# A change to a kernel

A Trainium2 kernel in raw Bass. Each change is traced through the code before it is run; then its result is given, and at the end why.

## The inputs

From the reference program:

~~~python
D_MODEL = 1024
BATCH = 1
SEQ = 512
DEPTH = 2
GRID_W = 64
CTX_LEN = 256
HEAD_DIM = 64
NA_HEADS = 4
NA_ROWS = 8
NA_COLS = 16
MLA_HEADS = 4
MLA_Q_LORA = 256
MLA_KV_LORA = 192
MLA_NOPE = 64
MLA_ROPE = 32
MLA_V = 64
SG_GROUPS = 4
SG_CHUNK = 128
SG_WIDTH = 256
GQA_HEADS = 4
GQA_KV_HEADS = 2
N_BRANCH = 4
BRANCH_WIDTH = 256
FFN_DIM = 2816
CONV_WIDTH = 3
Q_BLOCK = 128
ROPE_THETA = 10000.0
EPS = 1e-6
NEG_INF = -1e30
NA_IN = 3 * NA_HEADS * HEAD_DIM
MLA_IN = MLA_Q_LORA + MLA_KV_LORA + MLA_ROPE
SG_IN = 2 * SG_WIDTH
GQA_IN = (GQA_HEADS + 2 * GQA_KV_HEADS) * HEAD_DIM
IN_WIDTH = NA_IN + MLA_IN + SG_IN + GQA_IN
kernel_name = "hybrid_natten_mla_gmlp_gqa_diffusion_block"
~~~

The reference program's inputs, by name, type and shape:

~~~text
x: float32 [1, 512, 1024]
c: float32 [1, 1024]
ctx: float32 [1, 256, 1024]
c_ctx: float32 [1024]
w_ada: float32 [2, 1024, 6144]
b_ada: float32 [2, 6144]
w_in: float32 [2, 1024, 2272]
na_q_norm: float32 [2, 64]
na_k_norm: float32 [2, 64]
na_rpb: float32 [2, 4, 15, 31]
mla_cq_norm: float32 [2, 256]
mla_ckv_norm: float32 [2, 192]
mla_w_uq: float32 [2, 256, 384]
mla_w_ukv: float32 [2, 192, 512]
mla_q_norm: float32 [2, 96]
mla_k_norm: float32 [2, 96]
sg_v_norm: float32 [2, 256]
sg_w_s: float32 [2, 4, 128, 128]
sg_b_s: float32 [2, 4, 128]
gqa_q_norm: float32 [2, 64]
gqa_k_norm: float32 [2, 64]
w_branch: float32 [2, 4, 256, 1024]
w_gate: float32 [2, 4, 1024, 1024]
b_gate: float32 [2, 4, 1024]
w_out: float32 [2, 1024, 1024]
w_up: float32 [2, 1024, 5632]
conv_w: float32 [2, 3, 5632]
conv_b: float32 [2, 5632]
w_down: float32 [2, 2816, 1024]
~~~

## The kernel

This version passes the check below. Parts that the changes do not touch are left out, as marked.

~~~python
from contextlib import ExitStack
import concourse.bass as bass
from concourse import mybir
F32 = mybir.dt.float32
F32R = mybir.dt.float32r
ALU = mybir.AluOpType
ACT = mybir.ActivationFunctionType
AX = mybir.AxisListType
P = 128
D = 1024
KT = D // P
SEQ, CTX = 512, 256
T = SEQ + CTX
DEPTH = 2
# ... lines 15 to 20 left out
BW = KT * P
MLA_K = 96
EPS = 1e-6
NAW = 896
NA_WIN = ((0, 256, 0), (0, 384, 256), (128, 384, 256), (256, 256, 640))
IN_BLOCKS = (0, 1, 14, 2, 3, 12, 13, 5, 8, 9, 10, 11, 4, 6, 7, 4, 19, 15, 16, 17, 18, 20, 5)
V_NV, V_SU0, V_TOK, V_SU1, V_MV = 10, 16, 17, 21, 22
B_IN, B_IN_STORED = len(IN_BLOCKS), 21
B_MERGE = KT * (NBR + 1)
MERGE_HEAD = (1, 2, 0, 3, 4, 5)
B_LAYER = B_IN + B_MERGE + KT + 2 * FFN_T + KT * len(GROUPS)
B_LAYER_STORED = B_LAYER - B_IN + B_IN_STORED
N_BLOCKS = DEPTH * B_LAYER
ADA_T = 6 * KT
# ... lines 35 to 37 left out
N_PAR = C_CB + 2 * FFN_T
M_ONE, M_256, M_192, M_64, M_MLA, M_ID = range(6)
SH1, SC1, G1, SH2, SC2, G2 = (KT * i for i in range(6))
PH_ADA, PH_NORM1, PH_IN, PH_MERGE, PH_OUT, PH_NORM2, PH_FFN = range(7)
PHASES = PH_FFN + 2 * len(GROUPS)
ROT_MLA = [(i // 16) * 16 + (i + 8) % 16 for i in range(32)]
# ... lines 44 to 50 stand in the diff
scores s_cross s_tab s_top s_max s_exp s_rinv s_tr s_pt s_pu s_pv s_out s_mul s_hi s_lo
sg_u sg_act sg_sq sg_y0 sg_step sg_vn sg_mix sg_add sg_o sg_hi sg_lo
br_copy gate_sig gate_mul gate_add y_hi y_lo out_add
up_lin up_tap up_conv up_act up_mul up_hi up_lo down_add""".split()
class Base:
# ... lines 56 to 59 left out
    def advance(self, **counts):
        for name, n in counts.items():
            self.v[name] = self.v.get(name, 0) + n
# ... lines 63 to 66 left out
def segs(w):
    return [(0, SEQ), (SEQ, CTX)] if w == T else [(0, SEQ)]
def halves(w):
    return [(SEQ, CTX), (0, SEQ)] if w == T else [(0, SEQ // 2), (SEQ // 2, SEQ // 2)]
def stream(s0):
    return 1 if s0 >= SEQ else 0
class Unit:
    def __init__(self, kind, pair, heads, q0, keys, table):
        self.kind, self.pair, self.heads, self.q0, self.keys, self.table = kind, pair, heads, q0, keys, table
# ... lines 76 to 157 left out
def in_counts(l):
    its = items(l)
    n_rope = sum(i.rope is not None for i in its)
    return dict(sq=sum(len(i.src) for i in its), ss=len(its), y0=len(its), y_sq=len(its), newton=2 * len(its),
# ... lines 162 to 165 left out
def att_counts(l):
    us = units(l)
    n, g, tables = len(us), groups_before(us, len(us)), sum(x.table is not None for x in us)
# ... lines 169 to 177 stand in the diff
                    gate_add=(NBR - 1) * KT, y_hi=KT, y_lo=KT)
def up_counts(w, n):
    return dict(up_lin=2 * n, up_tap=(2 * len(segs(w)) - 1) * 2 * n, up_conv=2 * n, up_act=n, up_mul=n, up_hi=n,
                up_lo=n)
def hybrid_backbone_kernel(nc, x_in, cc_in, cb_in, w_ada, w_mod, w_all, par, sg_gain, sg_ws, sg_bs, bias_na, mask_na,
# ... lines 183 to 185 left out
    with es:
        def sb(name, shape, dt=F32):
            return es.enter_context(nc.sbuf_tensor(name, shape, dt))
        def sem(name):
            return es.enter_context(nc.semaphore(name))
        XY = sb("XY", [P, KT * T])
        H_hi, H_lo = sb("H_hi", [P, KT, T], F32R), sb("H_lo", [P, KT, T], F32R)
# ... lines 193 to 195 left out
        W_st = sb("W_st", [P, 2, BW])
        W_hi, W_lo = sb("W_hi", [P, 2, BW], F32R), sb("W_lo", [P, 2, BW], F32R)
        RA = sb("RA", [P, 7680])
        TM = sb("TM", [P, 5, T])
        PAR, MOD = sb("PAR", [P, N_PAR]), sb("MOD", [P, 2, ADA_T + ADA_1])
        CC, ADAB = sb("CC", [P, KT, 2]), sb("ADAB", [P, DEPTH * ADA_T])
        SGX = sb("SGX", [P, 1024])
        MT = sb("MT", [P, 6, P])
        ROPE = sb("ROPE", [P, 4, SEQ])
        SM = sb("SM", [P, 64])
        PS = es.enter_context(nc.psum_tensor("PS", [P, 4096], F32))
        X3 = XY[:, :].rearrange("p (k t) -> p k t", k=KT)
# ... lines 208 to 212 left out
        PB = [[XY[:, 3840 + T * i:3840 + T * (i + 1)] for i in range(2)], [XY[:, 5376:5376 + T], TM[:, 4, :]]]
        PT = [TMA[:, 2 * T * i:2 * T * (i + 1)] for i in range(2)]
        OUT, OUT_R = XY[:, 3584:3840], XY[:, 3712:3840]
# ... lines 216 to 221 stand in the diff
        MV = XY[:, 0:2 * T].rearrange("p (a b) -> p a b", a=6)
        SU = XY[:, 2 * T:4 * T].rearrange("p (a b) -> p a b", a=2)
# ... lines 224 to 232 left out
        ROPEF = ROPE[:, :, :].rearrange("p a t -> p (a t)")
        SHIFT_W = [RA[:, BW * i:BW * (i + 1)] for i in range(3)]
        SCALE_W, SCALE_P = [RA[:, 3 * BW:4 * BW], RA[:, 4 * BW:5 * BW], ROPEF[:, 0:BW]], ROPEF[:, BW:2 * BW]
        TMF = TM[:, :, :].rearrange("p a t -> p (a t)")
        MOD_W = [RA[:, 4608:4608 + BW], TMF[:, 0:BW]]
        CB = [RA[:, 6656:6656 + BW], RA[:, 5632:5632 + BW]]
        MOD_P, MOD_ACC = TMF[:, BW:2 * BW], TMF[:, 2 * BW:2 * BW + 24]
        BANKS = PS[:, 0:6 * 512].rearrange("p (b n) -> p b n", b=6)
        def pair(i, w=T):
            return PS[:, 1024 * i:1024 * i + w]
        def bank(i):
            return PS[:, 512 * i:512 * i + 512]
        def stat_at(w, h):
            s0, sn = halves(w)[h]
            at = 3072 + s0 if w == T else (2560, 3584)[h]
            return PS[:, at:at + sn]
# ... lines 249 to 252 left out
        EPSB = SM[:, 63:64]
# ... lines 254 to 291 left out
        S = {n: sem(n) for n in SIGNALS}
        w_loaded = [sem("w_loaded0"), sem("w_loaded1")]
        shift_loaded = [sem("shift_loaded0"), sem("shift_loaded1"), sem("shift_loaded2")]
        scale_loaded = [sem("scale_loaded0"), sem("scale_loaded1"), sem("scale_loaded2")]
        x_loaded = [sem("x_loaded%d" % i) for i in range(KT // 2)]
# ... lines 297 to 300 left out
        def wait(eng, name, value):
            if not isinstance(value, int) or value > 0:
                eng.wait_ge(S[name], value)
        def first(i):
            return isinstance(i, int) and i == 0
        def begin(eng, n, *others):
            for o in others:
                wait(eng, "phase_" + o, n)
        def end(eng, me):
            eng.drain().then_inc(S["phase_" + me], 1)
        def repeat(eng, n, body, peel_last=False):
# ... lines 312 to 314 left out
                    body(i, False)
            if peel_last and n > 1:
# ... lines 317 to 345 stand in the diff
                n = len(MERGE_HEAD)
                with sp.Fori(0, (B_LAYER - B_IN - n) // 2) as i:
                    for u in range(n, n + 2):
                        load(i * 2 + (b0 + B_IN + u), (b0 + B_IN + u) % 2,
                             i * 2 + (B_LAYER_STORED * l + B_IN_STORED + u))
            last = KT * (DEPTH * len(GROUPS) - 1) + 2 * (DEPTH - 1)
            for m in range(KT):
                sp.wait_ge(S["down_add"], last + m + 1)
                sp.dma_start(out[:, m, :], X3[:, m, 0:SEQ]).then_inc(S["out_stored"], 16)
            sp.wait_ge(S["out_stored"], 16 * KT)
        @block.gpsimd
        def _(pool):
            done_rope = [0]
            def rotate(l):
                tt = nc.gpsimd.tensor_tensor
                for it in items(l):
# ... lines 362 to 368 left out
                    tt(s, s, ROPE[r0:r1, it.rope + 1, :], ALU.mult).then_inc(S["rope_step"], 1)
                    tt(dl, dl, ROPE[r0:r1, it.rope, :], ALU.mult).then_inc(S["rope_step"], 1)
                    pool.wait_ge(S["rope_step"], n + 2)
                    tt(dl, dl, s, ALU.add).then_inc(S["rope_step"], 1)
            def load_mod(q, j):
                pool.dma_start(MOD_W[q], w_mod[bass.ds(j, 1), :, :].rearrange("a p n -> (a p) n")
# ... lines 375 to 381 left out
                        pool.wait_ge(S["mod_acc"], i * (2 * streams) + (2 * ADA_T * l + streams * (q - 1)))
                        load_mod(q, i * 2 + (ADA_1 + ADA_T * l + q))
# ... lines 384 to 393 stand in the diff
            for l in range(DEPTH):
                p0 = PHASES * l
                wait(pool, "mask_step", NHEAD * l)
                wait(pool, "sg_lo", 2 * l)
                pool.dma_start(SGG, sg_gain[l]).then_inc(S["sg_loaded"], 16)
                pool.dma_start(SGW[:, :, :], sg_ws[l]).then_inc(S["sg_loaded"], 16)
                pool.dma_start(SGB[:, :, :], sg_bs[l]).then_inc(S["sg_loaded"], 16)
                if l:
                    pool.wait_ge(S["down_add"], KT * len(GROUPS) + 2)
                    pool.dma_start(PAR[:, :], par[l]).then_inc(S["par_loaded"], 16)
# ... lines 404 to 407 left out
                pool.wait_ge(S["rope_loaded"], 16)
# ... lines 409 to 411 left out
                pool.dma_start(TAB, bias_na[l]).then_inc(S["bias_loaded"], 16)
                pool.dma_start(MASK, mask_na).then_inc(S["mask_loaded"], 16)
                pool.wait_ge(S["bias_loaded"], 16 * (l + 1))
                pool.wait_ge(S["mask_loaded"], 16 * (l + 1))
                for h in range(NHEAD):
                    nc.gpsimd.tensor_tensor(TAB[:, h, :], TAB[:, h, :], MASK, ALU.add).then_inc(S["mask_step"], 1)
                pool.wait_ge(S["s_pv"], units_done + units_until("gs", l))
                pool.dma_start(CB[0], cb_in[0]).then_inc(cb_loaded[0], 16)
                if l < DEPTH - 1:
                    pool.dma_start(CB[1], cb_in[1]).then_inc(cb_loaded[1], 16)
# ... lines 422 to 427 left out
                pool.dma_start(X3[:, 0:KT - 1, 0:w], x3[:, 0:KT - 1, 0:w]).then_inc(S["x_head"], 16)
                begin(pool, p0 + PH_MERGE + 1, "act", "dve")
                pool.dma_start(X3[:, KT - 1, 0:w], x3[:, KT - 1, 0:w]).then_inc(S["x_reloaded"], 16)
        @block.tensor
        def _(pe):
# ... lines 433 to 435 left out
            def mm(o, lhsT, rhs, start, stop):
                return nc.tensor.matmul(o, lhsT, rhs, start=start, stop=stop)
            def have_block(b):
                pe.wait_ge(S["w_hi"], b + 1)
                pe.wait_ge(S["w_lo"], b + 1)
            def gemm(pi, w, slot, terms):
                n = len(terms)
                for k, (c, r, m, hi, lo) in enumerate(terms):
                    for q, (x, y) in enumerate(((W_hi, hi), (W_hi, lo), (W_lo, hi))):
                        for s0, sn in segs(w):
                            ins = mm(pair(pi)[0:m, s0:s0 + sn], x[0:r, slot, c:c + m], y[0:r, s0:s0 + sn],
                                     k == 0 and q == 0, k == n - 1 and q == 2)
                return ins
            def gemm_k(pi, w, slot, k, n, hi, lo):
                for q, (x, y) in enumerate(((W_hi, hi), (W_hi, lo), (W_lo, hi))):
                    for s0, sn in segs(w):
# ... lines 452 to 461 stand in the diff
                                continue
                            if k == 0 and h == 0:
                                have_block(b + t)
                            if t == 0:
                                pe.wait_ge(S["norm_hi"], n_hi + KT * h + k + 1)
                                pe.wait_ge(S["norm_lo"], n_lo + KT * h + k + 1)
                            for q, (x, y) in enumerate(((W_hi, H_hi), (W_hi, H_lo), (W_lo, H_hi))):
                                ins = mm(pair(p + t)[:, s0:s0 + sn], x[:, (b + t) % 2, P * k:P * k + P],
# ... lines 470 to 491 stand in the diff
                mm(stat_at(w, h), MT[:, M_ONE, :], TT[:, s0:s0 + sn], True, False)
            def eighth_square(w, h):
                (s0, sn), b = halves(w)[h], base["sq"] - norm_counts()["sq"]
# ... lines 495 to 507 stand in the diff
                pe.wait_ge(S["sq"], base["sq"] + c + len(it.src))
                wait(pe, "newton", base["newton"] + 2 * i - 1 if i else 0)
                o0, o1 = it.rows
                for s0, sn in segs(it.w):
                    for q, (_, r0, r1, mat) in enumerate(it.src):
                        ins = mm(pair(3)[o0:o1, s0:s0 + sn], MT[r0:r1, mat, o0:o1],
                                 SQ[(c + q) % 2][r0:r1, s0:s0 + sn], q == 0, q == len(it.src) - 1)
                ins.then_inc(S["ss"], 1)
            def in_stage(l, ph):
# ... lines 517 to 525 left out
                def part(pi, w, slot, terms, k0, k1):
                    for k in range(k0, k1):
                        c, r, m, hi, lo = terms[k]
                        for q, (x, y) in enumerate(((W_hi, hi), (W_hi, lo), (W_lo, hi))):
                            for s0, sn in segs(w):
# ... lines 531 to 537 stand in the diff
                        pe.wait_ge(S["nv_copy"], base["nv_copy"] + 2 * (p - 3 - NV_TURNS[0]) + 2)
                        return
                    t = next(t for t in range(len(tiles)) if turn(t) == p - 3)
                    pe.wait_ge(S["in_raw"], base["in_raw"] + t + 1)
                def value_tiles(due):
                    for p in NV_TURNS:
                        free_pair(p)
                    for g in range(2):
                        b = b0 + V_NV + g
                        have_block(b)
# ... lines 548 to 557 left out
                        ins.then_inc(S["block_done"], 1)
# ... lines 559 to 647 left out
            def attention(l):
# ... lines 649 to 672 left out
                def my_bank(*turn):
                    t = turns.index(turn)
                    if t >= 2:
                        what, u, g = turns[t - 2]
# ... lines 677 to 683 left out
                def transposes(u, g):
                    first, stop = us[u].groups[g]
# ... lines 686 to 758 left out
            def out_tiles(w, k_tiles, free, made, pair_read, tail=False):
# ... lines 760 to 770 left out
                some(0, k_tiles - 1, k_tiles).then_inc(S["block_done"], 1)
                some(1, 3, k_tiles).then_inc(S["block_done"], 1)
                def body(i, _):
                    for u in range(2):
# ... lines 775 to 777 left out
                        wait(pe, free, i * 2 + (base[free] + u - 1))
# ... lines 779 to 785 left out
                for h, (s0, sn) in enumerate(halves(w)):
                    for t in (KT - 2, KT - 1):
# ... lines 788 to 790 left out
                        for k in range(k_tiles):
                            for q, (x, y) in enumerate(((W_hi, F_hi), (W_hi, F_lo), (W_lo, F_hi))):
                                ins = mm(pair(t % 2)[:, s0:s0 + sn], x[:, (b0 + t) % 2, P * k:P * k + P],
                                         y[:, k, s0:s0 + sn], k == 0 and q == 0, k == k_tiles - 1 and q == 2)
                            if h == 1 and t == KT - 2 and k == 2:
                                base.advance(**norm_counts())
                                seven_squares(w, 0)
                                eighth_square(w, 0)
                        ins.then_inc(S["block_done" if h else "out_half"], 1)
                base.advance(**{free: KT + 2})
            def ffn(l):
                w = width(l)
# ... lines 803 to 809 stand in the diff
                                continue
                            have_block(i * 4 + (b0 + u))
                            wait(pe, "up_conv", i * 4 + (base["up_conv"] + u - 3))
                            if first(i) and g and u >= 2:
                                pe.wait_ge(S["down_add"], base["down_add"] + u - 3)
                            gemm((u + 2) % 4, w, (b0 + u) % 2, H_TERMS).then_inc(S["block_done"], 1)
                    repeat(pe, n // 2, body)
                    done[0] += 2 * n
                    base.advance(**up_counts(w, n))
                    end(pe, "pe")
                    out_tiles(w, n, "down_add", "up_lo", "up_conv", l < DEPTH - 1 and g == len(GROUPS) - 1)
                    end(pe, "pe")
# ... lines 822 to 829 stand in the diff
                in_stage(l, p0 + PH_IN)
                attention(l)
                end(pe, "pe")
                merge(l, p0 + PH_MERGE)
# ... lines 834 to 839 left out
        def _(act):
            base = Base()
            done = [0]
            def op(o, i, func, **kw):
                return nc.scalar.activation(o, i, func, **kw)
            def split_hi(b, slot, n_loads):
                act.wait_ge(w_loaded[slot], n_loads)
                op(W_hi[:, slot, :], W_st[:, slot, :], ACT.Copy).then_inc(S["w_hi"], 1)
            def used(i, per, b, stop=False):
# ... lines 849 to 861 stand in the diff
                op(NY0[:, s0:s0 + sn], stat_at(w, h), ACT.Abs_reciprocal_sqrt, bias=EPSB).then_inc(S["y0"], 1)
                act.wait_ge(S["y0"], base["y0"] + h + 1)
                op(NRT[:, s0:s0 + sn], NY0[:, s0:s0 + sn], ACT.Square).then_inc(S["y_sq"], 1)
            def high(w, h, k, sh):
                s0, sn = halves(w)[h]
                act.wait_ge(S["norm_u"], base["norm_u"] + KT * h + k + 1)
                op(H_hi[:, k, s0:s0 + sn], NU[k % 3][:, s0:s0 + sn], ACT.Identity,
# ... lines 869 to 883 stand in the diff
                tiles, its, b0, w = in_tiles(l), items(l), done[0], width(l)
                subs = squares = n_hi = 0
                def square(t):
                    nonlocal squares
                    for i, (tile, r0, r1, _) in ((i, src) for i, it in enumerate(its) for src in it.src):
                        if tile != t:
                            continue
                        if squares >= 2:
                            users = [m for m, it in enumerate(its) for _ in it.src]
                            act.wait_ge(S["ss"], base["ss"] + users[squares - 2] + 1)
                        op(SQ[squares % 2][r0:r1, 0:tiles[t].w], RAW[t % 4][r0:r1, 0:tiles[t].w], ACT.Square
                           ).then_inc(S["sq"], 1)
                        squares += 1
                split = [src[0] for it in its if it.to in ("cq", "ckv") for src in it.src]
                for what, t in events():
                    if what == "values":
                        used(0, 0, b0 + V_NV)
                        act.wait_ge(S["block_done"], b0 + V_NV + 2)
                        for m in range(2):
                            v = pair(NV_TURNS[m] % 3)
                            op(colmajor(NVF[m][:, 0:SEQ]), rowmajor(v[:, 0:SEQ]), ACT.Copy).then_inc(S["nv_copy"], 1)
                            op(NVF[m][:, SEQ:T], v[:, SEQ:T], ACT.Copy).then_inc(S["nv_copy"], 1)
# ... lines 906 to 908 left out
                    if what == "gates":
                        act.wait_ge(S["block_done"], b0 + V_SU0 + 1)
                        act.wait_ge(S["in_zn"], base["in_zn"] + z_after(its, 13))
                        op(SU[:, 0, 0:w], pair(1, w), ACT.Copy).then_inc(S["sg_u"], 1)
                        used(0, 0, b0 + V_SU0)
                        continue
                    if what == "gemm":
                        x = tiles[t]
                        if x.last:
                            act.wait_ge(S["block_done"], b0 + x.visit + 1)
# ... lines 919 to 984 left out
            def attention(l):
# ... lines 986 to 997 left out
                def copy_pt(u, g):
                    first, stop = us[u].groups[g]
# ... lines 1000 to 1027 left out
            def merge(l, ph):
                begin(act, ph, "pe", "dve")
                w, b0 = width(l), done[0]
                def silu_c(c):
# ... lines 1032 to 1046 left out
                def sigmoid(i, u, r, b):
# ... lines 1048 to 1050 left out
                    op(SIG[:, r % 2, 0:w], pair(r % 2, w), ACT.Sigmoid,
                       bias=PAR[:, bass.ds(i * 2 + (u + C_BG + KT * r), 1)]).then_inc(S["gate_sig"], 1)
# ... lines 1053 to 1117 left out
            def ffn(l, ph):
                w = width(l)
                for g, n in enumerate(GROUPS):
                    begin(act, ph + 2 * g, "pe", "dve")
                    b0, t0 = done[0], sum(GROUPS[:g])
                    def body(i, _):
                        for u in range(4):
                            used(i, 4, b0 + u)
                            s, gate = u // 2, u % 2
                            wait(act, "up_lo", i * 2 + (base["up_lo"] + s - 1) if not first(i) else 0)
                            col = u // 2 + t0 + FFN_T * gate
                            op((UA, UG)[gate][:, s, 0:w], pair((u + 2) % 4, w), ACT.Identity,
                               scale=PAR[:, bass.ds(i * 2 + (C_W1 + col), 1)],
                               bias=PAR[:, bass.ds(i * 2 + (C_CB + col), 1)]).then_inc(S["up_lin"], 1)
                            if gate:
# ... lines 1133 to 1135 left out
                                op(F_hi[:, bass.ds(i * 2 + s, 1), 0:w].rearrange("p a t -> p (a t)"), UA[:, s, 0:w],
                                   ACT.Copy).then_inc(S["up_hi"], 1)
                    repeat(act, n // 2, body)
                    done[0] += 2 * n
                    base.advance(**up_counts(w, n))
                    end(act, "act")
                    begin(act, ph + 2 * g + 1, "pe", "dve")
                    last = g == len(GROUPS) - 1
                    out_tiles(w, "down_add", l == DEPTH - 1 and last,
                              SH1 + ADA_T * (l + 1) if l < DEPTH - 1 and last else None)
                    end(act, "act")
            act.wait_ge(S["cc_loaded"], 16)
            op(CC[:, :, :], CC[:, :, :], ACT.Silu).then_inc(S["silu_c"], 1)
# ... lines 1149 to 1161 stand in the diff
                end(act, "act")
                merge(l, p0 + PH_MERGE)
                end(act, "act")
                begin(act, p0 + PH_OUT, "pe", "dve")
# ... lines 1166 to 1168 left out
                ffn(l, p0 + PH_FFN)
        @block.vector
        def _(dve):
            base = Base()
            done = [0]
            def tt(o, a, b, f):
                return nc.vector.tensor_tensor(o, a, b, f)
            def stt(o, a, s, b, f0, f1):
                return nc.vector.scalar_tensor_tensor(o, a, s, b, f0, f1)
            def sub(o, a, hi):
                return tt(o, a, hi.bitcast(F32), ALU.subtract)
            def split_lo(slot, n_hi):
                dve.wait_ge(S["w_hi"], n_hi)
                sub(W_lo[:, slot, :], W_st[:, slot, :], W_hi[:, slot, :]).then_inc(S["w_lo"], 1)
            def used(i, per, b, stop=False):
                dve.wait_ge(S["block_done"], i * per + (b + 1))
                if not stop:
                    split_lo(b % 2, i * per + (b + 3))
            def newton(r0, r1, w, n, ss, y, t):
                m, y, t = pair(3)[r0:r1, 0:w], y[r0:r1, 0:w], t[r0:r1, 0:w]
                b = base["newton"] + 2 * n
                dve.wait_ge(S["y_sq"], base["y_sq"] + n + 1)
                dve.wait_ge(S["ss"], ss)
                stt(t, m, EPS, t, ALU.add, ALU.mult).then_inc(S["newton"], 1)
                dve.wait_ge(S["newton"], b + 1)
                stt(t, t, -3.0, y, ALU.add, ALU.mult).then_inc(S["newton"], 1)
                dve.wait_ge(S["newton"], b + 2)
            n_mod = [0]
            def one_plus_scale(c):
                m = MOD[:, :, c:c + KT]
                nc.vector.tensor_scalar(m, m, 1.0, -0.5, ALU.add, ALU.mult).then_inc(S["mod_step"], 1)
                n_mod[0] += 1
                dve.wait_ge(S["mod_step"], n_mod[0])
            def halve_gains(l):
                dve.wait_ge(S["par_loaded"], 16 * (l + 1))
                for a, b, x in ((C_NAQ, C_NAK, HD ** -0.5), (C_NAK, C_GQ, 1.0), (C_GQ, C_GK, HD ** -0.5),
                                (C_GK, C_MQ, 1.0), (C_MQ, C_MK, MLA_K ** -0.5), (C_MK, C_BG, 1.0)):
                    g = PAR[:, a:b]
# ... lines 1207 to 1232 stand in the diff
                b = base["newton"] + 2 * h
                dve.wait_ge(S["ss"], base["ss"] + h + 1)
                dve.wait_ge(S["y_sq"], base["y_sq"] + h + 1)
                stt(t, m, EPS, t, ALU.add, ALU.mult).then_inc(S["newton"], 1)
                dve.wait_ge(S["newton"], b + 1)
                stt(t, t, -3.0, y, ALU.add, ALU.mult).then_inc(S["newton"], 1)
                dve.wait_ge(S["newton"], b + 2)
            def product(w, h, k, sc):
                s0, sn = halves(w)[h]
                if k >= 3:
                    dve.wait_ge(S["norm_lo"], base["norm_lo"] + KT * h + k - 2)
                stt(NU[k % 3][:, s0:s0 + sn], X3[:, k, s0:s0 + sn], MOD[:, stream(s0), sc + k:sc + k + 1],
                    NRT[:, s0:s0 + sn], ALU.mult, ALU.mult).then_inc(S["norm_u"], 1)
            def low(w, h, k, sh):
                s0, sn = halves(w)[h]
# ... lines 1248 to 1264 stand in the diff
                z = n_lo = n_rope = 0
                for what, t in events():
                    if what == "values":
# ... lines 1268 to 1270 left out
                    if what == "gates":
# ... lines 1272 to 1280 left out
                    for q, (tile, s0, s1, _) in enumerate(it.src):
# ... lines 1282 to 1287 left out
                        elif it.to in ("nq", "nk"):
                            stt(colmajor(d[:, 0:SEQ]), rowmajor(src[r0:r1, 0:SEQ]), gain, rowmajor(RT[r0:r1, 0:SEQ]),
                                ALU.mult, ALU.mult).then_inc(S["in_zn"], 1)
# ... lines 1291 to 1294 left out
                        elif it.to == "mk":
                            for h in range(2):
                                e0, e1 = HD * h, HD * (h + 1)
                                stt(MK[it.idx + h][0:HD, :], src[e0:e1, 0:T], PAR[e0:e1, it.gain:it.gain + 1],
                                    RT[e0:e1, 0:T], ALU.mult, ALU.mult).then_inc(S["in_zn"], 1)
# ... lines 1300 to 1310 left out
                    if it.rope is not None:
                        dve.wait_ge(S["in_zn"], base["in_zn"] + z)
                        dl, s = rope_operands(it)
                        wait(dve, "rope_step", base["rope_step"] + 3 * n_rope)
# ... lines 1315 to 1321 left out
                def step(ins):
# ... lines 1323 to 1347 left out
            def attention(l):
# ... lines 1349 to 1367 left out
                def copy_pt(u, g):
                    first, stop = us[u].groups[g]
# ... lines 1370 to 1550 left out
            def ffn(l, ph):
                w = width(l)
                taps = 2 * len(segs(w)) - 1
                for g, n in enumerate(GROUPS):
                    begin(dve, ph + 2 * g, "pe", "act")
                    b0, t0 = done[0], sum(GROUPS[:g])
                    def body(i, _):
                        for u in range(4):
# ... lines 1559 to 1575 left out
                            if gate:
                                dve.wait_ge(S["up_conv"], i * 4 + (base["up_conv"] + u + 1))
                                dve.wait_ge(S["up_act"], i * 2 + (base["up_act"] + s + 1))
                                tt(UA[:, s, 0:w], UA[:, s, 0:w], UG[:, s, 0:w], ALU.mult).then_inc(S["up_mul"], 1)
# ... lines 1580 to 1586 left out
                    base.advance(**up_counts(w, n))
                    end(dve, "dve")
                    begin(dve, ph + 2 * g + 1, "pe", "act")
                    last = g == len(GROUPS) - 1
                    out_tiles(w, G2, "down_add", l == DEPTH - 1 and last,
                              (SC1 + ADA_T * (l + 1), SH1 + ADA_T * (l + 1)) if l < DEPTH - 1 and last else None)
                    end(dve, "dve")
            nc.vector.memset(EPSB, EPS).then_inc(S["eps_set"], 1)
# ... lines 1595 to 1608 stand in the diff
                attention(l)
                end(dve, "dve")
                merge(l, p0 + PH_MERGE)
                end(dve, "dve")
                begin(dve, p0 + PH_OUT, "pe", "act")
# ... lines 1614 to 1616 left out
                ffn(l, p0 + PH_FFN)
def kernel(**inputs):
# ... lines 1619 to 1633 left out
    w_ada = np.stack([col_tile(a["w_ada"][0][:, P * j:P * j + P]) for j in range(KT)])
    w_mod = np.concatenate([a["w_ada"][l].T.reshape(ADA_T, P, D) for l in range(DEPTH)])
    cb_in = np.stack([np.tile(a["c"], (P, 1)), np.tile(a["c_ctx"], (P, 1))])
    adab_in = np.concatenate([a["b_ada"][l].reshape(-1, P).T for l in range(DEPTH)], 1)
    blocks, pars, sgg, sgw, sgb, bias = [], [], [], [], [], []
# ... lines 1639 to 1706 left out
    for e, (first, dim, rows) in enumerate(((0, HD, P), (64, 32, 96))):
# ... lines 1708 to 1727 left out
~~~

## The check

Each version is built for the chip and then run in the instruction-level simulator with its race detector on. The run must end, and the outputs must be finite and agree with the reference within bounds. A version can fail by a data race, a semaphore race, a deadlock, NaN or inf, wrong values, a read of memory that it has not written, or a refusal by the build. The simulator fills memory that was never written with NaN and refuses most reads of bytes that still belong to an earlier tile.

## Change 1, to the kernel above

~~~diff
--- before.py
+++ after.py
@@ -44,7 +44,7 @@
 ROT_GQA = [(i + 16) % 32 for i in range(32)]
 SIGNALS = """
 w_hi w_lo block_done sub_gemm out_half phase_pe phase_act phase_dve
-ada_used scale_acc mod_step silu_c cc_loaded par_loaded rope_loaded const_loaded sg_loaded bias_loaded mask_loaded mask_step
+ada_used sq_pass sh_row sh_tr sh_add scale_acc mod_step silu_c cc_loaded par_loaded rope_loaded const_loaded sg_loaded bias_loaded mask_loaded mask_step
 adab_loaded eps_set cb_silu mod_acc mod_fold sq_sum x_head x_reloaded x_spilled out_stored
 sq ss y0 newton norm_u norm_hi norm_lo
 in_raw y_sq in_zn in_hi in_lo rope_shuf rope_step kr_copy nv_copy nv_tr nv_store tok_copy
@@ -169,9 +169,15 @@
     return dict(scores=n, s_max=n, s_exp=2 * n, s_rinv=n, s_tr=g, s_pt=copies_before(us, n, False),
                 s_pu=copies_before(us, n, True), s_pv=n, s_out=n, s_mul=n, s_hi=stores_before(us, n),
                 s_lo=stores_before(us, n), s_tab=2 * tables, s_top=tables)
-def norm_counts(by_halves=True):
-    return dict(sq=KT + 2 * by_halves, sq_sum=KT - 2 + by_halves, out_half=2 * by_halves, ss=2, y0=2, y_sq=2, newton=4,
-                norm_u=2 * KT, norm_hi=2 * KT, norm_lo=2 * KT)
+def norm_counts():
+    return dict(sq=KT + 2, sq_sum=KT - 1, out_half=2, ss=2, y0=2, y_sq=2, newton=4, norm_u=2 * KT, norm_hi=2 * KT,
+                norm_lo=2 * KT)
+def first_norm_counts():
+    return dict(sq=KT, ss=1, y0=1, y_sq=1, newton=2, norm_u=2 * KT, norm_hi=2 * KT, norm_lo=2 * KT)
+FIRST_LOADS = (("scale", 0), ("x", 0), ("scale", 1), ("x", 1), ("scale", 2), ("x", 2), ("w", 0), ("w", 1), ("x", 3),
+               ("scale", 3), ("scale", 4), ("shift", 0), ("shift", 1), ("shift", 2), ("scale", 5), ("shift", 3),
+               ("scale", 6), ("shift", 4), ("scale", 7), ("shift", 5), ("shift", 6), ("shift", 7))
+AHEAD = 5
 E7_BEHIND = {T: 4, SEQ: 2}
 SPLIT_BEHIND = {T: 1, SEQ: 0}
 MERGE_COUNTS = dict(sub_gemm=3 * KT, br_copy=NBR * KT, gate_sig=NBR * KT, gate_mul=NBR * KT,
@@ -216,6 +222,7 @@
         SQ, TT = [TM[:, 0, :], TM[:, 1, :]], TM[:, 4, :]
         NY0, NRT = TM[:, 2, :], TM[:, 3, :]
         NU = [SQ[0], SQ[1], NY0]
+        SH_ROW = [TT[0:2, P * i:P * i + P] for i in range(2)]
         Y0, RT = [XY[:, 3840:3840 + T], XY[:, 5376:5376 + T]], XY[:, 3840 + T:3840 + 2 * T]
         RAW = [TM[:, 2, :], TM[:, 3, :], XY[:, 2 * T:3 * T], XY[:, 3 * T:4 * T]]
         NVF = [XY[:, T * i:T * (i + 1)] for i in range(2)]
@@ -317,29 +324,33 @@
                 body(n - 1, True)
         @block.sync
         def _(sp):
-            def load(b, slot, stored, first=False):
-                if not first:
-                    sp.wait_ge(S["w_hi"], b - 1)
-                    sp.wait_ge(S["w_lo"], b - 1)
+            def load(b, slot, stored):
+                sp.wait_ge(S["w_hi"], b - 1)
+                sp.wait_ge(S["w_lo"], b - 1)
                 sp.dma_start(W_st[:, slot, :], w_all[bass.ds(stored, 1), :, :].rearrange("a p n -> (a p) n")
                              ).then_inc(w_loaded[slot], 16)
             sp.dma_start(CC[:, :, :], cc_in).then_inc(S["cc_loaded"], 16)
             for c in range(2):
                 sp.dma_start(CB[c], cb_in[c]).then_inc(cb_first[c], 16)
-            for j in range(KT):
-                if j >= 3:
-                    sp.wait_ge(S["scale_acc"], 2 * (j - 2))
-                sp.dma_start(SCALE_W[j % 3], w_mod[SC1 + j]).then_inc(scale_loaded[j % 3], 16)
-                if j >= 3:
-                    sp.wait_ge(S["ada_used"], j - 2)
-                sp.dma_start(SHIFT_W[j % 3], w_ada[j]).then_inc(shift_loaded[j % 3], 16)
-                if j < KT // 2:
+            for what, j in FIRST_LOADS:
+                if what == "scale":
+                    if j >= 3:
+                        sp.wait_ge(S["scale_acc"], 2 * (j - 2))
+                    sp.dma_start(SCALE_W[j % 3], w_mod[SC1 + j]).then_inc(scale_loaded[j % 3], 16)
+                elif what == "shift":
+                    if j >= 3:
+                        sp.wait_ge(S["ada_used"], j - 2)
+                    sp.dma_start(SHIFT_W[j % 3], w_ada[j]).then_inc(shift_loaded[j % 3], 16)
+                elif what == "x":
                     k = 2 * T * j
                     sp.dma_start(XY[:, k:k + 2 * T], x_in[:, k:k + 2 * T]).then_inc(x_loaded[j], 16)
+                else:
+                    sp.dma_start(W_st[:, j, :], w_all[IN_BLOCKS[j]]).then_inc(w_loaded[j], 16)
             for l in range(DEPTH):
                 b0 = B_LAYER * l
                 for v, stored in enumerate(IN_BLOCKS):
-                    load(b0 + v, (b0 + v) % 2, B_LAYER_STORED * l + stored, first=b0 + v < 2)
+                    if b0 + v >= 2:
+                        load(b0 + v, (b0 + v) % 2, B_LAYER_STORED * l + stored)
                 for v, stored in enumerate(MERGE_HEAD):
                     b = b0 + B_IN + v
                     load(b, b % 2, B_LAYER_STORED * l + B_IN_STORED + stored)
@@ -384,10 +395,6 @@
             pool.dma_start(ADAB[:, :], adab_in).then_inc(S["adab_loaded"], 16)
             pool.dma_start(MT[:, :, :], mats_in).then_inc(S["const_loaded"], 16)
             pool.dma_start(PAR[:, :], par[0]).then_inc(S["par_loaded"], 16)
-            for k in range(1, KT - 1):
-                pool.wait_ge(S["sq"], k + 1)
-                wait(pool, "sq_sum", k - 1)
-                nc.gpsimd.tensor_tensor(TT, SQ[0] if k == 1 else TT, SQ[k % 2], ALU.add).then_inc(S["sq_sum"], 1)
             pool.wait_ge(S["scale_acc"], 2 * KT)
             pool.dma_start(ROPE[:, :, :], rope_in).then_inc(S["rope_loaded"], 16)
             units_done = 0
@@ -452,10 +459,10 @@
                         ins = mm(pair(pi)[:, s0:s0 + sn], x[:, slot, P * k:P * k + P], y[:, k, s0:s0 + sn],
                                  k == 0 and q == 0, k == n - 1 and q == 2)
                 return ins
-            def two_early_tiles(w, b, p, late):
+            def two_early_tiles(w, b, p):
                 n_hi, n_lo = base["norm_hi"] - 2 * KT, base["norm_lo"] - 2 * KT
                 for h, (s0, sn) in enumerate(halves(w)):
-                    lag = KT if late and h == 0 else 3
+                    lag = KT if h == 0 else 3
                     for step in range(KT + lag):
                         for t, k in ((0, step), (1, step - lag)):
                             if not 0 <= k < KT:
@@ -470,22 +477,25 @@
                                          y[:, k, s0:s0 + sn], k == 0 and q == 0, k == KT - 1 and q == 2)
                             if k == KT - 1 and h:
                                 ins.then_inc(S["block_done"], 1)
-                        if late and h == 0 and step == 2:
+                        if h == 0 and step == 2:
                             seven_squares(w, 1)
-                        if late and h == 0 and step == 4:
+                        if h == 0 and step == 4:
                             eighth_square(w, 1)
             def f_terms(cols, first, rows=(P, P), m=P):
                 return [(c, rows[k % 2], m, F_hi[:, first + k, :], F_lo[:, first + k, :]) for k, c in enumerate(cols)]
             H_TERMS = [(P * k, P, P, H_hi[:, k, :], H_lo[:, k, :]) for k in range(KT)]
-            def ada_tile(o, w):
+            def shift_rows(j):
+                pe.wait_ge(shift_loaded[j % 3], 16 * (j // 3 + 1))
+                wait(pe, "sh_row", j - 1)
                 for k in range(KT):
-                    ins = mm(o, w[:, P * k:P * k + P], CC[:, k, :], k == 0, k == KT - 1)
-                return ins
-            def ada():
-                pe.wait_ge(S["silu_c"], 1)
-                for j in range(KT):
-                    pe.wait_ge(shift_loaded[j % 3], 16 * (j // 3 + 1))
-                    ada_tile(PS[:, 2 * j:2 * j + 2], SHIFT_W[j % 3]).then_inc(S["ada_used"], 1)
+                    ins = mm(bank(4 + j % 2)[0:2, 0:P], CC[:, k, :], SHIFT_W[j % 3][:, P * k:P * k + P], k == 0,
+                             k == KT - 1)
+                ins.then_inc(S["ada_used"], 1)
+            def shift_columns(j):
+                pe.wait_ge(S["sh_row"], j + 1)
+                pe.wait_ge(S["newton"], 1)
+                wait(pe, "sh_add", j - 1)
+                mm(bank(6 + j % 2)[:, 0:2], SH_ROW[j % 2], MT[0:2, M_ID, 0:2], True, True).then_inc(S["sh_tr"], 1)
             def seven_squares(w, h):
                 (s0, sn), b = halves(w)[h], base["sq_sum"] - norm_counts()["sq_sum"]
                 pe.wait_ge(S["sq_sum"], b + KT - 2 + h)
@@ -495,13 +505,30 @@
                 pe.wait_ge(S["sq"], b + KT + 2 * h)
                 mm(stat_at(w, h), MT[:, M_ONE, :], SQ[1][:, s0:s0 + sn], False, True).then_inc(S["ss"], 1)
             def first_norm():
-                pe.wait_ge(S["sq_sum"], KT - 2)
-                for h, (s0, sn) in enumerate(halves(T)):
-                    mm(stat_at(T, h), MT[:, M_ONE, :], TT[:, s0:s0 + sn], True, False)
-                pe.wait_ge(S["sq"], KT)
-                for h, (s0, sn) in enumerate(halves(T)):
-                    mm(stat_at(T, h), MT[:, M_ONE, :], SQ[1][:, s0:s0 + sn], False, True).then_inc(S["ss"], 1)
-                base.advance(**norm_counts(False))
+                pe.wait_ge(S["const_loaded"], 16)
+                for k in range(KT):
+                    pe.wait_ge(S["sq"], k + 1)
+                    for s0, sn in segs(T):
+                        ins = mm(pair(3)[:, s0:s0 + sn], MT[:, M_ONE, :], SQ[k % 2][:, s0:s0 + sn], k == 0, k == KT - 1)
+                    ins.then_inc(S["sq_pass"], 1)
+                pe.wait_ge(S["silu_c"], 1)
+                shift_rows(0)
+                shift_rows(1)
+                shift_columns(0)
+                for k in range(KT):
+                    if k + 2 < KT:
+                        shift_rows(k + 2)
+                    if k + 1 < KT:
+                        shift_columns(k + 1)
+                    for t in range(2):
+                        if k == 0:
+                            have_block(t)
+                        pe.wait_ge(S["norm_hi"], 2 * k + 2)
+                        pe.wait_ge(S["norm_lo"], 2 * k + 2)
+                        ins = gemm_k(t, T, t, k, KT, H_hi, H_lo)
+                        if k == KT - 1:
+                            ins.then_inc(S["block_done"], 1)
+                base.advance(**first_norm_counts())
             def statistic(its, i):
                 it = its[i]
                 c = sum(len(x.src) for x in its[:i])
@@ -531,7 +558,8 @@
                                 ins = mm(pair(pi)[0:m, s0:s0 + sn], x[0:r, slot, c:c + m], y[0:r, s0:s0 + sn],
                                          k == 0 and q == 0, k == len(terms) - 1 and q == 2)
                     return ins
-                two_early_tiles(T, b0, 0, l > 0)
+                if l:
+                    two_early_tiles(T, b0, 0)
                 begin(pe, ph, "act", "dve")
                 def free_pair(p):
                     if p - 3 in NV_TURNS:
@@ -803,7 +831,7 @@
                 for g, n in enumerate(GROUPS):
                     b0 = done[0]
                     if g == 0:
-                        two_early_tiles(w, b0, 2, True)
+                        two_early_tiles(w, b0, 2)
                     def body(i, _):
                         for u in range(4):
                             if first(i) and g == 0 and u < 2:
@@ -822,8 +850,6 @@
             for l in range(DEPTH):
                 p0, w = PHASES * l, width(l)
                 if l == 0:
-                    ada()
-                    pe.wait_ge(S["const_loaded"], 16)
                     first_norm()
                 end(pe, "pe")
                 end(pe, "pe")
@@ -849,13 +875,14 @@
                 act.wait_ge(S["block_done"], i * per + (b + 1))
                 if not stop:
                     split_hi(None, b % 2, i * (8 * per) + 16 * ((b + 2) // 2 + 1))
-            def squares_of_x(w):
-                for k in range(KT):
-                    act.wait_ge(x_loaded[k // 2], 16)
-                    wait(act, "sq_sum", k - 1 if k >= 2 else 0)
-                    op(SQ[k % 2][:, 0:w], X3[:, k, 0:w], ACT.Square).then_inc(S["sq"], 1)
-                for b in range(2):
-                    split_hi(b, b, 16)
+            def square_of_x(k):
+                act.wait_ge(x_loaded[k // 2], 16)
+                wait(act, "sq_pass", k - 1)
+                op(SQ[k % 2], X3[:, k, :], ACT.Square).then_inc(S["sq"], 1)
+            def shift_row(j):
+                act.wait_ge(S["ada_used"], j + 1)
+                wait(act, "sh_tr", j - 1)
+                op(SH_ROW[j % 2], bank(4 + j % 2)[0:2, 0:P], ACT.Copy).then_inc(S["sh_row"], 1)
             def root(w, h):
                 s0, sn = halves(w)[h]
                 act.wait_ge(S["ss"], base["ss"] + h + 1)
@@ -869,15 +896,29 @@
                    bias=MOD[:, stream(s0), sh + k:sh + k + 1]).then_inc(S["norm_hi"], 1)
             def load_root_table():
                 op(SM[:, 57:58], EPSB, ACT.Abs_reciprocal_sqrt)
-            def first_norm(ph):
+            def first_norm():
+                for k in range(6):
+                    square_of_x(k)
+                for b in range(2):
+                    split_hi(b, b, 16)
+                for k in range(6, KT):
+                    square_of_x(k)
+                act.wait_ge(S["eps_set"], 1)
                 load_root_table()
-                begin(act, ph, "pe", "dve")
-                for h in range(2):
-                    root(T, h)
-                for h in range(2):
-                    for k in range(KT):
-                        high(T, h, k, SH1)
-                base.advance(**norm_counts(False))
+                act.wait_ge(S["sq_pass"], KT)
+                op(NY0, pair(3, T), ACT.Abs_reciprocal_sqrt, bias=EPSB).then_inc(S["y0"], 1)
+                act.wait_ge(S["y0"], 1)
+                op(NRT, NY0, ACT.Square).then_inc(S["y_sq"], 1)
+                shift_row(0)
+                shift_row(1)
+                for k in range(KT):
+                    for h, (s0, sn) in enumerate(halves(T)):
+                        act.wait_ge(S["norm_u"], 2 * k + h + 1)
+                        op(H_hi[:, k, s0:s0 + sn], NU[k % 3][:, s0:s0 + sn], ACT.Identity,
+                           bias=MOD[:, stream(s0), SH1 + k:SH1 + k + 1]).then_inc(S["norm_hi"], 1)
+                    if k + 2 < KT:
+                        shift_row(k + 2)
+                base.advance(**first_norm_counts())
             def in_stage(l, ph):
                 begin(act, ph, "pe", "dve")
                 wait(act, "x_spilled", 16 * l)
@@ -1149,13 +1190,11 @@
             for c in range(2):
                 act.wait_ge(cb_first[c], 16)
                 op(CB[c], CB[c], ACT.Silu).then_inc(S["cb_silu"], 1)
-            squares_of_x(T)
-            act.wait_ge(S["eps_set"], 1)
             for l in range(DEPTH):
                 p0, w = PHASES * l, width(l)
                 end(act, "act")
                 if l == 0:
-                    first_norm(p0 + PH_NORM1)
+                    first_norm()
                 end(act, "act")
                 in_stage(l, p0 + PH_IN)
                 attention(l)
@@ -1207,26 +1246,31 @@
                     nc.vector.tensor_scalar_mul(g, g, -0.5 * x).then_inc(S["mod_step"], 1)
                 n_mod[0] += 6
                 dve.wait_ge(S["mod_step"], n_mod[0])
-            def ada():
-                for j in range(KT):
-                    dve.wait_ge(scale_loaded[j % 3], 16 * (j // 3 + 1))
-                    for c in range(2):
-                        if j == 0:
-                            dve.wait_ge(S["cb_silu"], c + 1)
-                        wait(dve, "scale_acc", 2 * j + c)
-                        nc.vector.tensor_tensor_reduce(SCALE_P, SCALE_W[j % 3], CB[c], 1.0, 0.0, ALU.mult, ALU.add,
-                                                       MOD[:, c, SC1 + j:SC1 + j + 1]).then_inc(S["scale_acc"], 1)
+            def scale_sums(j):
+                dve.wait_ge(scale_loaded[j % 3], 16 * (j // 3 + 1))
+                for c in range(2):
+                    if j == 0:
+                        dve.wait_ge(S["cb_silu"], c + 1)
+                    wait(dve, "scale_acc", 2 * j + c)
+                    nc.vector.tensor_tensor_reduce(SCALE_P, SCALE_W[j % 3], CB[c], 1.0, 0.0, ALU.mult, ALU.add,
+                                                   MOD[:, c, SC1 + j:SC1 + j + 1]).then_inc(S["scale_acc"], 1)
+            def scales(j0, j1):
                 dve.wait_ge(S["adab_loaded"], 16)
-                dve.wait_ge(S["scale_acc"], 2 * KT)
-                dve.wait_ge(S["ada_used"], KT)
-                v = PS[:, 0:2 * KT].rearrange("p (j c) -> p c j", c=2)
+                dve.wait_ge(S["scale_acc"], 2 * j1)
                 for c in range(2):
-                    m = MOD[:, c, SC1:SC1 + KT]
-                    tt(m, m, ADAB[:, SC1:SC1 + KT], ALU.add).then_inc(S["mod_step"], 1)
-                    tt(MOD[:, c, SH1:SH1 + KT], v[:, c, :], ADAB[:, SH1:SH1 + KT], ALU.add
-                       ).then_inc(S["mod_step"], 1)
-                n_mod[0] += 4
+                    m = MOD[:, c, SC1 + j0:SC1 + j1]
+                    tt(m, m, ADAB[:, SC1 + j0:SC1 + j1], ALU.add).then_inc(S["mod_step"], 1)
+                n_mod[0] += 2
                 dve.wait_ge(S["mod_step"], n_mod[0])
+                m = MOD[:, :, SC1 + j0:SC1 + j1]
+                nc.vector.tensor_scalar(m, m, 1.0, -0.5, ALU.add, ALU.mult).then_inc(S["mod_step"], 1)
+                n_mod[0] += 1
+                dve.wait_ge(S["mod_step"], n_mod[0])
+            def shift(j):
+                dve.wait_ge(S["sh_tr"], j + 1)
+                m = MOD[:, :, SH1 + j:SH1 + j + 1].rearrange("p c a -> p (c a)")
+                tt(m, bank(6 + j % 2)[:, 0:2], ADAB[:, SH1 + j:SH1 + j + 1].to_broadcast([P, 2]), ALU.add
+                   ).then_inc(S["sh_add"], 1)
             def root(w, h):
                 s0, sn = halves(w)[h]
                 m, y, t = stat_at(w, h), NY0[:, s0:s0 + sn], NRT[:, s0:s0 + sn]
@@ -1248,17 +1292,42 @@
                 dve.wait_ge(S["norm_hi"], base["norm_hi"] + KT * h + k + 1)
                 stt(H_lo[:, k, s0:s0 + sn], NU[k % 3][:, s0:s0 + sn], MOD[:, stream(s0), sh + k:sh + k + 1],
                     H_hi[:, k, s0:s0 + sn].bitcast(F32), ALU.add, ALU.subtract).then_inc(S["norm_lo"], 1)
-            def first_norm(ph):
-                begin(dve, ph, "pe", "act")
-                for h in range(2):
-                    root(T, h)
-                for h in range(2):
-                    for k in range(KT):
-                        product(T, h, k, SC1)
-                        if k:
-                            low(T, h, k - 1, SH1)
-                    low(T, h, KT - 1, SH1)
-                base.advance(**norm_counts(False))
+            def first_norm():
+                for j in range(3):
+                    scale_sums(j)
+                for b in range(2):
+                    dve.wait_ge(w_loaded[b], 16)
+                    split_lo(b, b + 1)
+                for j in range(3, AHEAD):
+                    scale_sums(j)
+                scales(0, AHEAD)
+                m = pair(3, T)
+                dve.wait_ge(S["sq_pass"], KT)
+                dve.wait_ge(S["y_sq"], 1)
+                stt(NRT, m, EPS, NRT, ALU.add, ALU.mult).then_inc(S["newton"], 1)
+                dve.wait_ge(S["newton"], 1)
+                stt(NRT, NRT, -3.0, NY0, ALU.add, ALU.mult).then_inc(S["newton"], 1)
+                dve.wait_ge(S["newton"], 2)
+                def low(k):
+                    for h, (s0, sn) in enumerate(halves(T)):
+                        dve.wait_ge(S["norm_hi"], 2 * k + h + 1)
+                        stt(H_lo[:, k, s0:s0 + sn], NU[k % 3][:, s0:s0 + sn],
+                            MOD[:, stream(s0), SH1 + k:SH1 + k + 1], H_hi[:, k, s0:s0 + sn].bitcast(F32),
+                            ALU.add, ALU.subtract).then_inc(S["norm_lo"], 1)
+                for k in range(KT):
+                    shift(k)
+                    wait(dve, "norm_lo", 2 * (k - 2))
+                    for s0, sn in halves(T):
+                        stt(NU[k % 3][:, s0:s0 + sn], X3[:, k, s0:s0 + sn],
+                            MOD[:, stream(s0), SC1 + k:SC1 + k + 1], NRT[:, s0:s0 + sn], ALU.mult, ALU.mult
+                            ).then_inc(S["norm_u"], 1)
+                    if k:
+                        low(k - 1)
+                    if k + AHEAD < KT:
+                        scale_sums(k + AHEAD)
+                        scales(k + AHEAD, k + AHEAD + 1)
+                low(KT - 1)
+                base.advance(**first_norm_counts())
             def in_stage(l, ph):
                 begin(dve, ph, "pe", "act")
                 tiles, its, b0, w = in_tiles(l), items(l), done[0], width(l)
@@ -1595,14 +1664,8 @@
             for l in range(DEPTH):
                 p0, w = PHASES * l, width(l)
                 if l == 0:
-                    ada()
-                    one_plus_scale(SC1)
+                    first_norm()
                 end(dve, "dve")
-                if l == 0:
-                    for b in range(2):
-                        dve.wait_ge(w_loaded[b], 16)
-                        split_lo(b, b + 1)
-                    first_norm(p0 + PH_NORM1)
                 halve_gains(l)
                 end(dve, "dve")
                 in_stage(l, p0 + PH_IN)
~~~

### Trace

1. Hunks in order.
 - New semaphores `sq_pass sh_row sh_tr sh_add`. `norm_counts` loses its flag; `first_norm_counts`, `FIRST_LOADS` and `AHEAD = 5` are added.
 - `SH_ROW`: two [2,128] pieces of TT (TM row 4).
 - Sync: the first loads (scale, x, w, shift) are reordered, and `load` skips b < 2.
 - Pool: the `sq_sum` loop is removed.
 - PE: `two_early_tiles` always takes the late form and runs in `in_stage` only `if l`. `ada` becomes `shift_rows` (banks 4/5) and `shift_columns` (banks 6/7). `first_norm` sums squares in pair(3) and runs tiles 0 and 1.
 - ACT: `square_of_x`, `shift_row` and a new `first_norm`; the `eps_set` wait moves into it.
 - DVE: `scale_sums`, `scales`, `shift` and a new `first_norm`.

2. Counts. Does `first_norm_counts` match the increments? sq: 8 squares. ss: none is incremented, yet the table says `ss=1`. `base["ss"]` would become 1 while the semaphore stays 0, so this needs a check. In the new code PE's `first_norm` increments `sq_pass`, never `ss`: `ins.then_inc(S["sq_pass"], 1)`. y0 1, y_sq 1, newton 2, norm_u/hi/lo 16 all match real increments; ss does not.

3. Follow ss. The first user afterwards is `in_stage` at l=0. PE `statistic` ends `ins.then_inc(S["ss"], 1)`; item 0 raises ss to 1. ACT `square` waits `S["ss"], base["ss"] + users[squares - 2] + 1`, and ACT's base is advanced by `first_norm_counts()`, so `base["ss"]` = 1. For squares = 2, if users[0] = 0, the wait is ss >= 2. The old code raised ss twice with `ss=2`, so the two agreed there. Every later wait now asks for one more than the matching increment.

4. Does an increment elsewhere in the printed diff supply that one? Increments of `ss` printed: `eighth_square` (called from `two_early_tiles`, now only `if l` or in the FFN, and from `out_tiles`) and `statistic`. At l=0 before `in_stage`, the order is `first_norm`, `end`, `end`, `in_stage`; none of these raises ss. `shift_rows` raises `ada_used` and `shift_columns` raises `sh_tr`.

5. Consequence by hand. Before `in_stage`, ss = 0 and base = 1. PE `statistic(its, i)` waits `S["sq"], base["sq"] + c + len(it.src)`; base sq = 8 agrees with 8 squares. After item 0, ss = 1. The root of item 0 needs the matmul of item 0, and DVE's newton waits `dve.wait_ge(S["ss"], ss)`. The value of `ss` is passed on a line left out, but any value formed as base + i + 1 is 2 for item 0, which only item 1's statistic supplies. PE before item 1: `wait(pe, "newton", base["newton"] + 2 * i - 1 if i else 0)`, that is newton >= base + 1, item 0's first newton step. That step on DVE is behind its ss wait. So PE item 1 waits for DVE item 0, and DVE item 0 waits for PE item 1's ss: a cycle.

6. Independently of the left-out argument, ACT's `square` is printed. With the third square it waits `base["ss"] + users[0] + 1` = 1 + 0 + 1 = 2, the statistic of item 1. Statistic 1 needs newton >= base + 1; newton for item 0 needs `y_sq` >= base + 1, from ACT's root of item 0, whose order against the third square lies in left-out lines. The last item is certain in shape: statistic increments total `ss=len(its)`, while a wait formed from base + len(its) for the last item needs one more than is ever raised before `in_stage` ends.

7. Other places, briefly. Loads: does sync stall? scale3 waits scale_acc 2, scale5 6, scale7 10. DVE does sums 0..4 before the norm, giving 10. shift3 waits ada_used 1, shift7 waits 5 (PE k=2). x3 and w0, w1 come before the first wait. No stall. Slots j%3 are rewritten only after the count of j-3.

8. Squares: `wait(act, "sq_pass", k - 1)`. At k=2 it needs pass 0 done, at k=7 passes 0..5; SQ[k%2] is free. PE sums in banks 6 and 7, with start at k=0 in each bank.

9. Does `shift_columns` overwrite pair(3) while it is read? It waits `newton` >= 1, the stt that reads m; ACT's read is behind y0 and y_sq. Bank reuse for j waits sh_add >= j-1, DVE's read of j-2. For j=7 that is 6. Rows: banks 4/5 wait sh_row >= j-1. SH_ROW[j%2] waits sh_tr >= j-1. All close, and each bank has one engine at a time.

10. Does ACT read MOD's shift column before it is written? ACT waits `norm_u` >= 2k+1, a DVE product issued after `shift(k)`; sh_add is not waited on by ACT. The Trainium skill calls VectorE's queue strict FIFO with a flush per op, and a reader behind a later op's completion comes after that flush. This is thin but not the first trouble.

11. NU[k%3] reuse: `wait(dve, "norm_lo", 2 * (k - 2))`, at k=3 needing 2, which is low(0) in both halves. At k=7 it is 10, lows 0..4. NU[2] = NY0 is written at k=2, after newton 2. Tiles 0 and 1 use slots 0 and 1 with block_done raised twice, as the skipped `two_early_tiles` did for l=0.

12. The pipeline has no cycle within `first_norm`: at PE iteration k, `shift_columns(k+1)` needs sh_row k+2 from ACT iteration k-1 and comes before the gemm that needs norm_lo 2k+2. DVE reaches low(k) after shift(k+1). At k=7 low(7) is run last.

13. Weighing. The base of `ss` is moved by 1 in `first_norm_counts` while no printed line raises `ss` in the first norm. PE's printed statistic for item 1 waits on newton of item 0, and DVE's newton waits on `ss`. On every schedule the waits formed from the base stand one above the semaphore. The forecast is that the run stops in the first `in_stage`, with engines waiting for ever. The remaining doubt is the left-out argument of `newton`, though ACT's printed wait uses the same base.

Verdict before the run: it deadlocks (chance of passing: 6 in 100).

### Result

The version deadlocked.

~~~text
DeadlockException: Deadlock detected!
simulate(): machine quiescent with 19 timeline(s) still parked — deadlock:
  core 0 I-10707: parked on SemWait { wait: SyncWait { sync_type: semaphore, id: 135, ant_name: Some("ss"), wait_mode: sem_ge_imm, wait_value: Some(2), wait_reg: None }, receive_overhead_ns: 8 }
  core 0 I-14475: parked on SemWait { wait: SyncWait { sync_type: semaphore, id: 100, ant_name: Some("w_hi"), wait_mode: sem_ge_imm, wait_value: Some(4), wait_reg: None }, receive_overhead_ns: 7 }
  core 0 I-347: parked on SemWait { wait: SyncWait { sync_type: semaphore, id: 146, ant_name: Some("rope_shuf"), wait_mode: sem_ge_imm, wait_value: Some(1), wait_reg: None }, receive_overhead_ns: 35 }
[cut]
~~~

## Trying a fix

Steps 2 to 6 found it: `ss=1` in `first_norm_counts` counts an increment that the first norm never makes. The message, cut, shows a wait parked on `ss` at 2. Dropping the entry restores agreement; `sq_pass` already orders the first norm's sums.

~~~diff
--- before.py
+++ after.py
@@ -174,5 +174,5 @@
                 norm_lo=2 * KT)
 def first_norm_counts():
-    return dict(sq=KT, ss=1, y0=1, y_sq=1, newton=2, norm_u=2 * KT, norm_hi=2 * KT, norm_lo=2 * KT)
+    return dict(sq=KT, y0=1, y_sq=1, newton=2, norm_u=2 * KT, norm_hi=2 * KT, norm_lo=2 * KT)
 FIRST_LOADS = (("scale", 0), ("x", 0), ("scale", 1), ("x", 1), ("scale", 2), ("x", 2), ("w", 0), ("w", 1), ("x", 3),
                ("scale", 3), ("scale", 4), ("shift", 0), ("shift", 1), ("shift", 2), ("scale", 5), ("shift", 3),
~~~

With the entry gone, the base of `ss` stays 0 on every engine, so item 0 waits for 1, which its own statistic raises. The old `root` read this base before any advance, so a missing name likely reads as 0. The other entries match their increments. The remaining risk is a fault hidden by the deadlock: a fixed count in a left-out line, or the shift column that ACT reads behind `norm_u` alone. Chance of passing: 83 in 100.

The patched version passed the check.

The run confirms the cure: with `ss=1` gone the check passes, though the patched version was not run on a chip. It gives up no overlap and no part of the change, and the entries left in `first_norm_counts` match their printed increments. The forecast's reading of a missing name as 0 guessed at left-out lines of `Base`; the run agrees with it. The check accepts the shift column that ACT reads behind `norm_u` alone; the run does not settle that order for a chip.

## Why change 1 failed

A declared count must equal the increments issued; the rule comes from the code, whose waits are offset by `base`. Before the change the old first norm raised `ss` once per half, and its table declared two, so they agreed. A chip would likely hang too (not run): the Trainium skill's page on debugging hangs lists unsatisfiable semaphore waits as a cause.

The trace in hindsight. Steps 2 to 5 decided it. Steps 5 and 6 leaned on left-out lines, and said so: the `ss` argument passed to DVE's `newton`, and the order of ACT's root against its third square. The result settles that some instruction waited for `ss` at 2, not which engine owned it.

Step 10's doubt, ACT reading the shift column without waiting on `sh_add`, was left thin, and the ground of that step's answer is weak: the Trainium skill's VectorE page calls the flush after each op a start-to-start gap, not a data-visibility fence. The patched version keeps those lines and passed the simulator, race detector on, which settles nothing about a chip.

To carry over. When a change adds, drops or replaces a semaphore's increments in one phase, recount every entry of that phase's declared counts against the increments still issued there, because later waits are offset by the declared numbers.
